# Four gated feed-forward layers and two attention-mixing layers over 256 tokens

A Trainium2 kernel in raw Bass, and a series of changes to it. Each change is traced through the code, then its result is given.

The kernel runs six phases, F0, M0, F1, F2, M1 and F3, over a residual `x` held in SBUF. The sync engine streams weights in numbered units into four `raw` slots; the scalar engine copies each unit into `w_hi`, and the vector engine subtracts to get `w_lo`. The tensor engine multiplies these F32R pairs in three products per tile (`three`) and accumulates in PSUM banks. In the mixers a static plan gives every transpose, score and head item a slot, and score tiles alternate between banks 4 and 5. Counting semaphores order the engines: `raw_in`, `hi_done`, `lo_done` and `unit_used` for the weights, and `scored`, `read_a` and `read_d` for the score banks.

## The inputs

The reference program's inputs, by name, type and shape:

~~~text
x: float32 [1, 256, 1024]
positions: int32 [1, 256]
ffn1_norm: float32 [1, 1024]
ffn1_w_gate: float32 [1, 1024, 2816]
ffn1_w_up: float32 [1, 1024, 2816]
ffn1_w_down: float32 [1, 2816, 1024]
mix_norm: float32 [1, 1024]
w_in: float32 [1, 1024, 5120]
b_gate: float32 [1, 2048]
w_branch_moba: float32 [1, 512, 1024]
w_branch_sb: float32 [1, 512, 1024]
w_out: float32 [1, 1024, 1024]
ffn2_norm: float32 [1, 1024]
ffn2_w_gate: float32 [1, 1024, 2816]
ffn2_w_up: float32 [1, 1024, 2816]
ffn2_w_down: float32 [1, 2816, 1024]
final_norm: float32 [1024]
ffn1_norm_2: float32 [1024]
ffn1_w_gate_2: float32 [1024, 2816]
ffn1_w_up_2: float32 [1024, 2816]
ffn1_w_down_2: float32 [2816, 1024]
mix_norm_2: float32 [1024]
w_in_2: float32 [1024, 4816]
b_forget_2: float32 [8]
fox_q_norm_2: float32 [64]
fox_k_norm_2: float32 [64]
dsa_q_norm_2: float32 [64]
dsa_k_norm_2: float32 [64]
rel_bias_2: float32 [32, 8]
w_branch_a_2: float32 [512, 1024]
w_branch_b_2: float32 [512, 1024]
w_out_2: float32 [1024, 1024]
ffn2_norm_2: float32 [1024]
ffn2_w_gate_2: float32 [1024, 2816]
ffn2_w_up_2: float32 [1024, 2816]
ffn2_w_down_2: float32 [2816, 1024]
~~~

## The kernel

This version passes the check below. Parts that the changes do not touch are left out, as marked.

~~~python
from contextlib import ExitStack
import concourse.bass as bass
from concourse import mybir
F32 = mybir.dt.float32
F32R = mybir.dt.float32r
I32 = mybir.dt.int32
ALU = mybir.AluOpType
ACT = mybir.ActivationFunctionType
AX_X = mybir.AxisListType.X
P = 128
SEQ = 256
DM = 1024
FF = 2816
HD = 64
NH = 8
HW = NH * HD
KC = DM // P
TT = SEQ // P
NB = 512
CH = 256
NCH = FF // CH
EPS = 1e-6
NEG = -1e30
TOPK = min(256, SEQ // 4)
SC = 384
SLOTS = 4
UNIT = 2048
DMAS = 2
FFN_UNITS = 2 * NCH + NCH
PROJ = 10
MIX_UNITS = 2 * PROJ + 4 + 4
BASE = {}
# ... lines 33 to 37 left out
UNITS = _n
TILES = {"F0": 0, "M0": 14, "F1": 30, "F2": 44, "M1": 58, "F3": 74}
FFN_OF = {"F0": 0, "F1": 1, "F2": 2, "F3": 3}
PREP_OF = {"F0": 0, "M0": 1, "F1": 2, "F2": 3, "M1": 4, "F3": 5}
NARROW = BASE["M1"] + 2
NW = 208
def steps_of(phase):
    b = BASE[phase]
    if phase[0] == "F":
        s = [[b + 2 * c, b + 2 * c + 1] for c in range(NCH)]
        d = b + 2 * NCH
        return s + [[u for u in (d + i, d + i + 1) if u < d + NCH] for i in range(0, NCH, 2)]
    return [[b + 2 * j, b + 2 * j + 1] for j in range(MIX_UNITS // 2)]
PHASES = ("F0", "M0", "F1", "F2", "M1", "F3")
STEPS = [(ph, i, us) for ph in PHASES for i, us in enumerate(steps_of(ph))]
def next_units(phase, i):
    n = next(k for k, s in enumerate(STEPS) if s[:2] == (phase, i)) + 1
    return STEPS[n][2] if n < len(STEPS) else []
def landed(u):
    n = sum(DMAS + (v in (NARROW, NARROW + 1)) for v in range(u % SLOTS, u + 1, SLOTS))
    return 16 * n
TY_AT = (38, 43)
def items_of(b):
    if b == 0:
        out = [(11, "TR", ("qa", 0)), (11, "TR", ("qa", 1)), (12, "TR", ("ka", 0)), (12, "TR", ("ka", 1))]
        out += [(t, "SM", ("moba", h)) for h, t in enumerate((14, 15, 17, 18, 19, 21, 22, 23))]
        out += [(20, "TR", ("qb", 0)), (20, "TR", ("qb", 1)), (24, "TR", ("kb", 0)), (24, "TR", ("kb", 1))]
        out += [(t, "SB", ("sb", h)) for h, t in enumerate((25, 27, 28, 30, 31, 33, 34, 36))]
        out += [(TY_AT[0], "TY", (0, 0)), (TY_AT[0] + 1, "TY", (0, 1)), (TY_AT[1], "TY", (1, 0)), (TY_AT[1], "TY", (1, 1))]
    else:
        out = [(6, "TR", ("iq", 0)), (7, "TR", ("iq", 1)), (11, "TR", ("kk", 0)), (11, "TR", ("kk", 1)),
               (13, "CU", ())]
        out += [(12 + h, "IX", h) for h in range(NH)]
        out += [(15, "TR", ("fq", 0)), (15, "TR", ("fq", 1)), (19, "TR", ("fk", 0)), (19, "TR", ("fk", 1))]
        out += [(t, "SM", ("fox", h)) for h, t in enumerate((21, 22, 23, 25, 26, 27, 28, 29))]
        out += [(29, "TR", ("dq", 0)), (30, "TR", ("dq", 1))]
        out += [(t, "SM", ("dsa", h)) for h, t in enumerate(range(32, 40))]
        out += [(TY_AT[0], "TY", (0, 0)), (TY_AT[0] + 1, "TY", (0, 1)), (TY_AT[1], "TY", (1, 0)), (TY_AT[1], "TY", (1, 1))]
    return sorted(out, key=lambda x: x[0])
class Item:
    pass
def plan():
    items, i, m, reads = {0: [], 1: []}, 0, 0, {"a": 0, "d": 0}
    ix = softs = sbs = 0
    flat = []
    for b in (0, 1):
        for slot, kind, what in items_of(b):
            it = Item()
            it.b, it.slot, it.kind, it.what, it.i, it.m = b, slot, kind, what, i, m
            it.reader = "a" if kind in ("TR", "IX") else "d"
            reads[it.reader] += 1
            it.read = reads[it.reader]
            if kind == "IX":
                it.ix = ix
                ix += 1
            if kind == "SM":
                it.softs = softs
                softs += 1
            if kind == "SB":
                it.sbs = sbs
                sbs += 1
            if kind in ("SM", "SB"):
                m += 1
            i += 1
            items[b].append(it)
            flat.append(it)
    return items, flat
ITEMS, FLAT = plan()
HEADS = [it for it in FLAT if it.kind in ("SM", "SB")]
SM_AT = dict(soft=1, turn=2, out=3, norm=4)
SB_AT = dict(clamp=1, keep=2, sum=3, weigh=4, out=5, norm=6)
LAST_SLOT = 48
INV_FREQ = [500000.0 ** (-k * 2.0 / 16) for k in range(8)]
C_ID, C_CAUSAL, C_PAST, C_ONE, C_LE, C_GE, C_ALL = 0, 128, 512, 896, 1024, 1152, 1280
def build(nc, a, out):
    ctx = ExitStack()
    with ctx:
        def sb(name, shape, dt=F32):
            return ctx.enter_context(nc.sbuf_tensor(name, shape, dt))
        def sem(name):
            return ctx.enter_context(nc.semaphore(name))
        bank = [ctx.enter_context(nc.psum_tensor(f"bank{i}", [P, NB], F32)) for i in range(8)]
# ... lines 120 to 131 left out
        with hid:
            hT_hi = hid.enter_context(nc.sbuf_tensor("hT_hi", [P, FF // P, SEQ], F32R))
            hT_lo = hid.enter_context(nc.sbuf_tensor("hT_lo", [P, FF // P, SEQ], F32R))
        mix = ctx.enter_context(ExitStack())
        def mb(name, shape, dt=F32):
            return mix.enter_context(nc.sbuf_tensor(name, shape, dt))
# ... lines 138 to 140 left out
        with turned_a:
            yT_a_hi, yT_a_lo = (turned_a.enter_context(nc.sbuf_tensor(n, [P, HW // P, SEQ], F32R))
# ... lines 143 to 149 left out
        with split_soft:
            soft_hi, soft_lo = ([split_soft.enter_context(nc.sbuf_tensor(f"{n}{i}", [P, SC], F32R)) for i in range(2)]
# ... lines 152 to 155 left out
        with late:
            kT_b = late.enter_context(nc.sbuf_tensor("kT_b", [P, HW // P, SEQ], F32))
            v_b = late.enter_context(nc.sbuf_tensor("v_b", [P, TT, HW], F32))
            tri_r = late.enter_context(nc.sbuf_tensor("tri_r", [P, 2 * P], F32R))
            b_row = [late.enter_context(nc.sbuf_tensor(f"b_row{i}", [P, NB], F32)) for i in range(2)]
# ... lines 161 to 170 left out
        def cols(n):
            at[0] += n
            return small[:, at[0] - n:at[0]]
# ... lines 174 to 197 left out
        onehot = gate[0:32, 1, 0:SC]
        gain_zf = gate[:, 1, 0:DM]
        tri_ge = gate[:, 1, DM:DM + P]
        lag_rows = gate[0:NH, 1, SC:2 * SC]
        raw_in = [sem(f"raw_in{i}") for i in range(SLOTS)]
        hi_done = sem("hi_done")
        lo_done = sem("lo_done")
        unit_used = sem("unit_used")
        tile_done = sem("tile_done")
        x_in = [sem("x_in0"), sem("x_in1")]
        ident_in = sem("ident_in")
        const_in = sem("const_in")
        gain_in = sem("gain_in")
        gained = sem("gained")
        x_turned = sem("x_turned")
        xT_hi_done = sem("xT_hi_done")
        xT_lo_done = sem("xT_lo_done")
        squared = sem("squared")
        rstd_done = sem("rstd_done")
# ... lines 217 to 273 left out
        bias_rows = nc.dram_tensor("bias_rows", [NH, P, SC], F32).ap()
# ... lines 275 to 283 left out
        GAIN_OF = {"F0": 0, "M0": 1, "F1": 2, "Z": 3, "F2": 4, "M1": 5, "F3": 6}
        Q_FFN = [(0, 0), (0, 1), (1, 0), (1, 1)]
        Q_MIX = [(0, 0), (1, 0), (0, 1), (1, 1)]
        PREV = dict(zip(PHASES[1:], PHASES))
        NEXT = dict(zip(PHASES, PHASES[1:]))
        EARLY = {"M0": 1, "F1": 2, "F2": 1, "M1": 1, "F3": 2}
        def quarters(ph):
            return Q_MIX if ph in ("F0", "F1", "F3") else Q_FFN
        def turn_banks(ph):
            return [4, 5, 6, 7] if ph in ("F0", "F1", "F3") else [0, 1, 6, 7]
        def acc_bank(ph, tt, n):
            return bank[2 + 2 * tt + n] if ph[0] == "F" else bank[2 * n + tt]
# ... lines 296 to 301 left out
            elif q % 2 == 0:
                eng.wait_ge(tile_done, TILES[ph] + PROJ + 4 + q // 2 + 1)
            else:
                eng.wait_ge(unit_used, BASE[ph] + MIX_UNITS - 2 + 2 * (q // 2))
        def wait_chunk(eng, ph, j, tt):
            if tt == 0:
                eng.wait_ge(tile_done, TILES[ph] + j + 1)
            else:
                eng.wait_ge(unit_used, BASE[ph] + 2 * j + 2)
        def head_bank(it):
            return bank[6 + it.m % 2]
        def rsqrt(eng, link, who, dst, src, n, mean):
            v, y, t = (z[:, 0:n] for z in newton[who])
            y0 = guess[who][:, 0:n]
            link(eng.tensor_scalar(v, src, mean, EPS, ALU.mult, ALU.add))
            link(eng.tensor_scalar(y0, v.bitcast(I32), -0.5, float(0x5F3759DF), ALU.mult, ALU.add))
            link(eng.tensor_scalar(v, v, -0.5, None, ALU.mult))
            y0 = y0.bitcast(F32)
            for k in range(3):
                y1 = dst if k == 2 else y
                link(eng.tensor_tensor(t, y0, y0, ALU.mult))
                link(eng.tensor_tensor(t, t, v, ALU.mult))
                if who == 0:
                    ins = eng.scalar_tensor_tensor(y1, t, 1.5, y0, ALU.add, ALU.mult)
                else:
                    link(eng.tensor_scalar(t, t, 1.5, None, ALU.add))
                    ins = eng.tensor_tensor(y1, t, y0, ALU.mult)
                if k < 2:
                    link(ins)
                y0 = y1
            return ins
        def head_norm(eng, link, who, src, dst, n):
            sums = (hss, hss_p)[who]
            tmp = gate[:, :, 3 * NB:3 * NB + n * HD]
# ... lines 336 to 354 left out
        MIX_IN = 16 * 10
        @block.sync
        def _(sp):
            def load_x(n):
                c = slice(n * NB, (n + 1) * NB)
                for tt in range(TT):
                    sp.dma_start(x[:, tt, c], a["x"][0, tt * P:(tt + 1) * P, c]).then_inc(x_in[n], 16)
            def free(u, i=0, k=0):
                if u >= SLOTS:
                    sp.wait_ge(lo_done, u + k * i - SLOTS + 1)
            def put(u, dst, src):
                sp.dma_start(dst, src).then_inc(raw_in[u % SLOTS], 16)
            def load_gate_up(f, c, hf, u, i=0, k=0):
                free(u, i, k)
                slot = raw[u % SLOTS][:].rearrange("p (k n) -> p k n", k=4)
                for s in range(2):
                    w = a[ffn_w[f][s]].rearrange("(k p) (c n) -> p k c n", p=P, n=CH)
                    put(u, slot[:, :, s * CH:(s + 1) * CH], w[:, 4 * hf:4 * hf + 4, c, :])
            def load_rows(w, u, r0, rows, c0, width):
                free(u)
                slot = raw[u % SLOTS][:, 0:rows * width].rearrange("p (k n) -> p k n", k=rows)
                w = w.rearrange("(k p) n -> p k n", p=P)
                h = rows // 2
                for s in range(2):
                    put(u, slot[:, s * h:(s + 1) * h, :], w[:, r0 + s * h:r0 + (s + 1) * h, c0:c0 + width])
            def load_narrow(u, hf):
                free(u)
                slot = raw[u % SLOTS][:, 0:4 * NW].rearrange("p (k n) -> p k n", k=4)
                w = a["w_in_2"].rearrange("(k p) n -> p k n", p=P)[:, 4 * hf:4 * hf + 4, :]
                put(u, slot[:, :, 0:8], w[:, :, 1536:1544])
                put(u, slot[:, :, 8:136], w[:, :, 2056:2184])
                put(u, slot[:, :, 136:208], w[:, :, 2696:2768])
            for ph in PHASES:
                u0 = BASE[ph]
                if ph[0] == "F":
                    f = FFN_OF[ph]
                    for c in range(1):
                        for hf in range(2):
                            load_gate_up(f, c, hf, u0 + 2 * c + hf)
                            if ph == "F0":
                                load_x(hf)
                    if ph == "F0":
                        load_gate_up(f, 1, 0, u0 + 2)
                        load_gate_up(f, 1, 1, u0 + 3)
                        load_gate_up(f, 2, 0, u0 + 4)
                        load_gate_up(f, 2, 1, u0 + 5)
                        first = 3
                    else:
                        first = 1
                    n = (NCH - first) // 2
# ... lines 405 to 424 left out
            for q, (tt, n) in enumerate(Q_FFN):
                sp.wait_ge(gained, 4 * 7 + q + 1)
                sp.dma_start(out[0, tt * P:(tt + 1) * P, n * NB:(n + 1) * NB],
                             x[:, tt, n * NB:(n + 1) * NB]).then_inc(stored, 16)
            sp.wait_ge(stored, 16 * 4)
        @block.gpsimd
        def _(pool):
# ... lines 432 to 443 left out
            pool.dma_start(lgt[0:32, 0:NH], a["rel_bias_2"]).then_inc(table_in, 16)
            pool.wait_ge(hi_done, 4)
            pool.dma_start(const[:, P:], a["consts"][:, P:C_GE]).then_inc(const_in, 16)
            for m in range(1, 7):
# ... lines 448 to 451 left out
                if m == 1:
                    pool.wait_ge(vrow_sb, 1)
                    pool.dma_start(bias_rows, lag_rows.rearrange("h (o c) -> h o c", o=1).to_broadcast([NH, P, SC]))\
                        .then_inc(vrow_out, 16)
                    pool.wait_ge(unit_used, BASE["F0"] + FFN_UNITS)
                    pool.dma_start(tri_ge, a["consts"][:, C_GE:]).then_inc(tri_in, 16)
                    for g in range(4):
# ... lines 459 to 474 left out
            def link(ins):
                chain[0] += 1
                ins.then_inc(pool_chain, 1)
                pool.wait_ge(pool_chain, chain[0])
# ... lines 479 to 481 left out
            for h in range(NH):
                if h >= 2:
                    pool.wait_ge(read_d, dsa[h - 2].read)
                pool.tensor_tensor(soft[h % 2][:, 0:P], sel[:, 0:P], toep[:, h, P:2 * P], ALU.add)
                pool.tensor_tensor(soft[h % 2][:, P:SC], sel[:, P:SC], toep[:, h, :], ALU.add).then_inc(bias_ready, 1)
        @block.scalar
        def _(act):
            chain = [0]
            def link(ins):
                chain[0] += 1
                ins.then_inc(act_chain, 1)
                act.wait_ge(act_chain, chain[0])
            def split_hi(u, i=0, k=0):
                n = 4 * NW if u in (NARROW, NARROW + 1) else UNIT
                act.wait_ge(raw_in[u % SLOTS], landed(u) + 16 * DMAS * (k // SLOTS) * i)
                if u >= SLOTS:
                    act.wait_ge(unit_used, u + k * i - SLOTS + 1)
                act.activation(w_hi[u % SLOTS][:, 0:n], raw[u % SLOTS][:, 0:n], ACT.Copy).then_inc(hi_done, 1)
            def turned_hi(ph, qs):
                for q in qs:
                    tt, n = quarters(ph)[q]
                    act.wait_ge(x_turned, 4 * PREP_OF[ph] + q + 1)
                    act.activation(xT_hi[:, 4 * n:4 * n + 4, tt * P:(tt + 1) * P],
                                   bank[turn_banks(ph)[q]][:].rearrange("p (k t) -> p k t", k=4),
                                   ACT.Copy).then_inc(xT_hi_done, 1)
            def square(g, after):
                for tt in range(TT):
                    act.wait_ge(gained, after[tt])
                    if 2 * g + tt > 0:
                        act.wait_ge(squared, 2 * g + tt)
                    act.activation(gate[:, 0, 0:DM], x[:, tt, :], ACT.Square,
                                   accum_out=ss[:, 2 * g + tt:2 * g + tt + 1]).then_inc(squared, 1)
# ... lines 514 to 529 left out
                    act.activation(gsil[tt], bank[2 * (c % 2) + tt][:, 0:CH], ACT.Silu,
                                   scale=rstd[:, 2 * g + tt:2 * g + tt + 1]).then_inc(silu_done, 1)
            def hidden_hi(ph, c, i=0):
                act.wait_ge(h_turned, NCH * FFN_OF[ph] + c + 2 * i + 1)
                act.activation(hT_hi[:, bass.ds(2 * c + 4 * i, 2), :],
                               bank[6 + c % 2][:].rearrange("p (k t) -> p k t", k=2), ACT.Copy).then_inc(hT_hi_done, 1)
            def ffn(ph):
                u0 = BASE[ph]
                if ph == "F0":
                    split_hi(u0)
                    turned_hi(ph, (0, 1))
                    split_hi(u0 + 1)
                    turned_hi(ph, (2, 3))
                else:
                    turned_hi(ph, range(4))
                split_hi(u0 + 2)
                squares(ph)
                split_hi(u0 + 3)
                act.wait_ge(rstd_done, GAIN_OF[ph] + 1)
                with act.Fori(0, (NCH - 1) // 2) as i:
                    for j in range(2):
                        silu(ph, j, i)
                        split_hi(u0 + 4 + 2 * j, i, 4)
                        hidden_hi(ph, j, i)
                        split_hi(u0 + 5 + 2 * j, i, 4)
                for s in range(NCH, NCH + 6):
                    us = next_units(ph, s)
                    if s == NCH:
                        silu(ph, NCH - 1)
                    for u in us[:1]:
                        split_hi(u)
                    if s == NCH:
                        hidden_hi(ph, NCH - 1)
                    for u in us[1:]:
                        split_hi(u)
                    if ph == "F0" and s == NCH + 1:
                        act.wait_ge(vrow_mm, 1)
                        act.activation(lag_rows, bank[1][0:NH, 0:SC], ACT.Copy).then_inc(vrow_sb, 1)
                    if ph == "F0" and s == NCH + 2:
                        act.wait_ge(ang_done, 1)
                        act.activation(sinr, sinr, ACT.Sin).then_inc(sin_done, 1)
                        act.activation(cosr, cosr, ACT.Sin).then_inc(sin_done, 1)
            def mixer(b):
                ph = ("M0", "M1")[b]
# ... lines 574 to 577 left out
                def r(tt):
                    return rstd[:, 2 * g + tt:2 * g + tt + 1]
                def evac(j):
                    def mv(dst, src, last=False):
                        ins = act.activation(dst, src, ACT.Copy, scale=r(tt))
                        if last:
                            ins.then_inc(evac_act, 1)
# ... lines 585 to 607 left out
                def gate_rows(j):
                    for tt in range(TT):
                        wait_chunk(act, ph, j, tt)
                        act.activation(gate[:, tt, (j - 6) * NB:(j - 5) * NB], bank[2 * (j % 2) + tt][:], ACT.Copy,
                                       scale=r(tt)).then_inc(gated, 1)
                def turn(it):
# ... lines 614 to 617 left out
                    S = bank[4 + it.i % 2]
                    t = slice(tt * P, (tt + 1) * P)
                    full = S[:].rearrange("p (k t) -> p k t", k=4)
                    if name == "cu":
                        act.activation(ncum_hi[:], S[0:NH, 0:SEQ], ACT.Copy, scale=-1.0).then_inc(cum_hi, 1)
                        return
                    elif name == "kk":
# ... lines 625 to 634 left out
                def exps(it):
                    act.wait_ge(maxed, it.softs + 1)
                    if it.m >= 2:
                        act.wait_ge(head_out if HEADS[it.m - 2].kind == "SB" else turned, it.m - 1)
                    k = 2 * (it.m % 8)
                    s, e = score[it.m % 2], prob[it.m % 2]
# ... lines 641 to 644 left out
                def copy_turned(it):
                    act.wait_ge(turned, it.m + 1)
                    if it.m >= 2:
                        act.wait_ge(head_out, it.m - 1)
                    act.activation(probT[it.m % 2][:], head_bank(it)[:, 0:SC], ACT.Copy).then_inc(copied, 1)
                def sb_softplus(it):
                    act.wait_ge(clamped, it.sbs + 1)
                    t = soft[it.m % 2]
                    link(act.activation(t[:], t[:], ACT.Exp))
                    act.activation(t[:], t[:], ACT.Ln, bias=1.0).then_inc(softplus, 1)
                def sb_weights(it):
                    act.wait_ge(weighed, it.sbs + 1)
                    e = prob[it.m % 2]
                    act.activation(e[:], e[:], ACT.Exp).then_inc(w_done, 1)
                def relu(it):
                    act.wait_ge(scored, it.i + 1)
                    if it.ix >= 2:
                        act.wait_ge(indexed, it.ix - 1)
                    act.activation(soft[it.ix % 2][:], bank[4 + it.i % 2][:, 0:SC], ACT.Relu,
                                   scale=HD ** -0.5).then_inc(read_a, 1)
                def y_turned(it):
                    br, tt = it.what
                    act.wait_ge(scored, it.i + 1)
                    if br == 1:
                        act.wait_ge(unit_used, BASE[ph] + 2 * PROJ)
                    act.activation(yT_hi[br][:, :, tt * P:(tt + 1) * P],
                                   bank[4 + it.i % 2][:].rearrange("p (k t) -> p k t", k=4),
                                   ACT.Copy).then_inc(y_hi, 1)
                for slot in range(LAST_SLOT):
                    j, q = divmod(slot, 4)
# ... lines 675 to 688 left out
                    if b == 0 and slot == 13:
                        act.wait_ge(tri_in, 16)
                        act.activation(tri_r[:, P:2 * P], ones, ACT.Copy)
                        act.activation(tri_r[:, 0:P], tri_ge, ACT.Copy).then_inc(tri_done, 1)
                    for it in ITEMS[b]:
                        if slot - it.slot == 1 and it.kind in ("TR", "CU"):
# ... lines 695 to 703 left out
                        if it.kind == "SB" and d == SB_AT["weigh"]:
                            sb_weights(it)
                        if it.kind == "SB" and d == SB_AT["clamp"]:
                            sb_softplus(it)
                    if slot in (41, 42, 44, 45):
                        if slot == 41:
                            act.wait_ge(gated if b == 1 else evac_dve, 8)
                        g_rows = gate[:, (slot - 1) % 2 if slot < 44 else slot % 2, (slot // 44) * DM:(slot // 44 + 1) * DM]
                        act.activation(g_rows, g_rows, ACT.Sigmoid).then_inc(sigmoid, 1)
                    if slot == 40:
                        act.preload_act_table_set("sigmoid_and_others")
                    if slot == 45:
                        act.preload_act_table_set("silu_and_others")
                late_units = next_units(ph, 12)
                for q, (tt, n) in enumerate(Q_MIX):
                    act.wait_ge(m_turned, 4 * b + q + 1)
                    act.activation(xT_hi[:, 4 * n:4 * n + 4, tt * P:(tt + 1) * P],
                                   bank[4 + q][:].rearrange("p (k t) -> p k t", k=4), ACT.Copy).then_inc(mT_hi, 1)
                    if tt == 1:
                        split_hi(late_units[n])
                for u in next_units(ph, 13):
                    split_hi(u)
            act.preload_act_table_set("silu_and_others")
            act.dma_start(gain[0][:, 0:NB], a[gains[0]][0:NB].partition_broadcast(P)).then_inc(x_in[0], 16)
            act.dma_start(ident, a["consts"][:, 0:P]).then_inc(ident_in, 16)
            act.dma_start(gain[0][:, NB:], a[gains[0]][NB:].partition_broadcast(P)).then_inc(x_in[1], 16)
            ffn("F0")
            mixer(0)
            ffn("F1")
            ffn("F2")
            mixer(1)
            ffn("F3")
        @block.vector
        def _(dve):
            chain = [0]
            def link(ins):
                chain[0] += 1
                ins.then_inc(dve_chain, 1)
                dve.wait_ge(dve_chain, chain[0])
            def split_lo(u, i=0, k=0):
                n = 4 * NW if u in (NARROW, NARROW + 1) else UNIT
                dve.wait_ge(hi_done, u + k * i + 1)
                s = u % SLOTS
                dve.tensor_tensor(w_lo[s][:, 0:n], raw[s][:, 0:n], w_hi[s][:, 0:n], ALU.subtract).then_inc(lo_done, 1)
            def residual(ph, q):
                prev = PREV.get(ph)
# ... lines 750 to 758 left out
            def turned_lo(ph, q):
                tt, n = quarters(ph)[q]
                dve.wait_ge(xT_hi_done, 4 * PREP_OF[ph] + q + 1)
                t = slice(tt * P, (tt + 1) * P)
                dve.tensor_tensor(xT_lo[:, 4 * n:4 * n + 4, t],
                                  bank[turn_banks(ph)[q]][:].rearrange("p (k t) -> p k t", k=4),
                                  xT_hi[:, 4 * n:4 * n + 4, t], ALU.subtract).then_inc(xT_lo_done, 1)
            def seam(ph):
                g = GAIN_OF[ph]
                if g:
                    dve.wait_ge(gain_in, 16 * g)
                if ph == "F2":
                    link(dve.tensor_tensor(gain_zf, gain[1][:], gain[0][:], ALU.mult))
                if ph == "F0":
                    for h in range(2):
                        split_lo(h)
                        turned_lo(ph, 2 * h)
                        turned_lo(ph, 2 * h + 1)
                    return
                order = ("r0", "r1", "r2", "l0", "l1", "r3", "l2", "l3") if quarters(ph) == Q_MIX else \
                        ("r0", "r1", "l0", "r2", "l1", "r3", "l2", "l3")
                for what in order:
                    (residual if what[0] == "r" else turned_lo)(ph, int(what[1]))
            def rms(g):
                dve.wait_ge(squared, 2 * (g + 1))
                rsqrt(dve, link, 0, rstd[:, 2 * g:2 * g + 2], ss[:, 2 * g:2 * g + 2], 2, 1.0 / DM).then_inc(rstd_done, 1)
                dve.wait_ge(rstd_done, g + 1)
# ... lines 786 to 799 left out
            def scale_x():
                for tt in range(TT):
                    ins = dve.tensor_scalar(x[:, tt, :], x[:, tt, :], rstd[:, 6 + tt:7 + tt], None, ALU.mult)
                link(ins)
# ... lines 804 to 810 left out
            def hidden_lo(ph, c, i=0):
                dve.wait_ge(hT_hi_done, NCH * FFN_OF[ph] + c + 2 * i + 1)
                k = bass.ds(2 * c + 4 * i, 2)
                dve.tensor_tensor(hT_lo[:, k, :], bank[6 + c % 2][:].rearrange("p (k t) -> p k t", k=2),
                                  hT_hi[:, k, :], ALU.subtract).then_inc(hT_lo_done, 1)
            def ffn(ph):
                u0 = BASE[ph]
                seam(ph)
                split_lo(u0 + 2)
                if ph == "F2":
                    two_norms()
                else:
                    rms(GAIN_OF[ph])
                split_lo(u0 + 3)
                with dve.Fori(0, (NCH - 1) // 2) as i:
                    for j in range(2):
                        hidden(ph, j, i)
                        split_lo(u0 + 4 + 2 * j, i, 4)
                        hidden_lo(ph, j, i)
                        split_lo(u0 + 5 + 2 * j, i, 4)
                for s in range(NCH, NCH + 6):
                    us = next_units(ph, s)
                    if s == NCH:
                        hidden(ph, NCH - 1)
                    for u in us[:1]:
                        split_lo(u)
                    if s == NCH:
                        hidden_lo(ph, NCH - 1)
                    for u in us[1:]:
                        split_lo(u)
                    if ph == "F0" and s == NCH + 1:
                        angles()
                    if ph == "F2" and s == NCH + 1:
                        scale_x()
            def angles():
                dve.wait_ge(pos_in, 32)
                dve.wait_ge(freq_set, 1)
                link(dve.tensor_copy(posf, posi))
                for tt in range(TT):
                    ins = dve.tensor_scalar(sinr[:, 8 * tt:8 * tt + 8], freq, posf[:, tt:tt + 1], None, ALU.mult)
                link(ins)
                link(dve.tensor_scalar(ki, sinr, 0.15915494309189535, None, ALU.mult))
                link(dve.tensor_copy(cosr, ki))
                for part in (-6.28125, -0.0019350051879882812, -3.0199159819567953e-07):
                    link(dve.scalar_tensor_tensor(sinr, cosr, part, sinr, ALU.mult, ALU.add))
                link(dve.tensor_scalar(sinr, sinr, 3.1415925, -3.1415925, ALU.min, ALU.max))
                link(dve.scalar_tensor_tensor(cosr, sinr, -1.0, sinr, ALU.mult, ALU.max))
                dve.tensor_scalar(cosr, cosr, -1.0, 1.5707963267948966, ALU.mult, ALU.add).then_inc(ang_done, 1)
            def mixer(b):
                ph = ("M0", "M1")[b]
                g = GAIN_OF[ph]
                u0 = BASE[ph]
# ... lines 863 to 881 left out
                def norm_rows(c0, evacs):
                    dve.wait_ge(evac_act, evacs)
                    v = xg[:, :, c0:c0 + HW]
                    head_norm(dve, link, 0, v, v, NH).then_inc(rows_ready, 1)
                def narrow():
# ... lines 887 to 894 left out
                    link(ins)
                    dve.scalar_tensor_tensor(lgt, lgf, -1.0, lgf, ALU.mult, ALU.max).then_inc(logf, 1)
                    dve.tensor_scalar(hg[:, 0:1], hg[:, 0:1], HD ** -0.5, None, ALU.mult)
                    link(dve.tensor_scalar(hg[:, 2:3], hg[:, 2:3], HD ** -0.5, None, ALU.mult))
                def log_f():
                    dve.wait_ge(lnf, 1)
                    dve.scalar_tensor_tensor(lgf, lgf, 0.0, lgt, ALU.min, ALU.subtract).then_inc(rows_ready, 1)
                def gate_rows(j):
                    for tt in range(TT):
# ... lines 904 to 909 left out
                def soften(it):
                    dve.wait_ge(scored, it.i + 1)
                    if it.softs >= 2:
                        dve.wait_ge(exped, it.softs - 1)
                    S, s = bank[4 + it.i % 2], score[it.m % 2]
                    kind, h = it.what
# ... lines 916 to 922 left out
                    link(dve.tensor_reduce(rowmax[:, k + 1:k + 2], s[:, P:SC], AX_X, ALU.max))
                    dve.tensor_scalar(rowmax[:, k:k + 2], rowmax[:, k:k + 2], -1.0, None, ALU.mult).then_inc(maxed, 1)
                def finish_head(it):
                    br = 0 if it.what[0] in ("moba", "fox") else 1
                    h = it.what[1]
                    O = head_bank(it)[:, SC:NB]
                    c = slice(h * HD, (h + 1) * HD)
                    if it.kind == "SM":
                        k = 2 * (it.m % 8)
                        dve.wait_ge(exped, it.softs + 1)
                        link(dve.reciprocal(rowinv[:, k:k + 2], rowsum[:, k:k + 2]))
                        dve.wait_ge(head_out, it.m + 1)
                        dve.tensor_scalar(y[br][:, 0, c], O[:, 0:HD], rowinv[:, k:k + 1], None, ALU.mult)
                        dve.tensor_scalar(y[br][:, 1, c], O[:, HD:P], rowinv[:, k + 1:k + 2], None, ALU.mult)\
                            .then_inc(head_read, 1)
                    else:
                        dve.wait_ge(head_out, it.m + 1)
                        dve.tensor_copy(y[br][:, :, c], O.rearrange("p (t d) -> p t d", t=TT)).then_inc(head_read, 1)
                def sb_clamp(it):
                    dve.wait_ge(scored, it.i + 1)
                    if HEADS[it.m - 2].kind == "SM":
                        dve.wait_ge(exped, HEADS[it.m - 2].softs + 1)
                    else:
                        dve.wait_ge(weighed, it.sbs - 1)
                    s = score[it.m % 2]
                    dve.tensor_tensor(s[:], bank[4 + it.i % 2][:, 0:SC], past, ALU.add).then_inc(read_d, 1)
                    dve.wait_ge(read_d, it.read)
                    dve.tensor_scalar(soft[it.m % 2][:], s[:], 30.0, None, ALU.min).then_inc(clamped, 1)
                def sb_keep(it):
                    dve.wait_ge(softplus, it.sbs + 1)
                    k = it.m % 2
                    t, hi, lo = soft[k], soft_hi[k], soft_lo[k]
                    link(dve.tensor_tensor(t[:], score[k][:], t[:], ALU.max))
                    dve.wait_ge(head_out if HEADS[it.m - 2].kind == "SM" else turned, it.m - 1)
                    link(dve.tensor_copy(hi[:], t[:]))
                    dve.tensor_tensor(lo[:], t[:], hi[:], ALU.subtract).then_inc(kept, 1)
                def sb_weigh(it):
                    dve.wait_ge(turned, it.m + 1)
                    dve.wait_ge(head_out, it.m - 1)
                    dve.tensor_tensor(prob[it.m % 2][:], score[it.m % 2][:], head_bank(it)[:, 0:SC], ALU.subtract)\
                        .then_inc(weighed, 1)
                def accumulate(it):
                    h = it.what
                    dve.wait_ge(read_a, it.read)
                    for tt, c in ((0, slice(0, P)), (1, slice(P, SC))):
# ... lines 968 to 973 left out
                    ins.then_inc(indexed, 1)
                    dve.wait_ge(indexed, it.ix + 1)
                    if h == NH - 1:
                        link(dve.tensor_tensor(index, index, causal, ALU.add))
# ... lines 978 to 999 left out
                def cum_lo(it):
                    dve.wait_ge(cum_hi, 1)
                    dve.scalar_tensor_tensor(ncum_lo[:], bank[4 + it.i % 2][0:NH, 0:SEQ], -1.0, ncum_hi[:],
                                             ALU.mult, ALU.subtract).then_inc(read_d, 1)
                def y_turned(it):
                    br, tt = it.what
                    dve.wait_ge(y_hi, 4 * b + 2 * br + tt + 1)
                    t = slice(tt * P, (tt + 1) * P)
                    dve.tensor_tensor(yT_lo[br][:, :, t], bank[4 + it.i % 2][:].rearrange("p (k t) -> p k t", k=4),
                                      yT_hi[br][:, :, t], ALU.subtract).then_inc(read_d, 1)
                def merge(br, qs=range(4)):
                    for q in qs:
# ... lines 1012 to 1074 left out
                def merged_lo(q):
                    tt, n = Q_MIX[q]
                    dve.wait_ge(mT_hi, 4 * b + q + 1)
                    t = slice(tt * P, (tt + 1) * P)
                    dve.tensor_tensor(xT_lo[:, 4 * n:4 * n + 4, t],
                                      bank[4 + q][:].rearrange("p (k t) -> p k t", k=4),
                                      xT_hi[:, 4 * n:4 * n + 4, t], ALU.subtract).then_inc(mT_lo, 1)
                split_lo(u0 + 24)
                merged_lo(0)
# ... lines 1084 to 1104 left out
        def _(pe):
            def three(dst, st, hi, lo, mhi, mlo, start, stop):
                pe.matmul(dst, st(hi), mhi, start=start, stop=False)
                pe.matmul(dst, st(hi), mlo, start=False, stop=False)
                return pe.matmul(dst, st(lo), mhi, start=False, stop=stop)
            def rows(u, width, k4, col=0, n=NB):
                o = k4 * width + col
                return w_hi[u % SLOTS][:, o:o + n], w_lo[u % SLOTS][:, o:o + n]
            def four(u, tt, dst, k0, first, last, n=NB, hi=xT_hi, lo=xT_lo):
                for k4 in range(4):
                    mh, ml = rows(u, n, k4, 0, n)
                    m = three(dst, lambda z, k=k0 + k4: z[:, k, tt * P:(tt + 1) * P], hi, lo, mh, ml,
                              first and k4 == 0, last and k4 == 3)
                return m
# ... lines 1119 to 1144 left out
            def chunk_tile(ph, c, hf, tt, i=0):
                m = four(BASE[ph] + 2 * c + hf, tt, bank[2 * (c % 2) + tt][:], 4 * hf, hf == 0, hf == 1)
                if tt == 1:
                    m.then_inc(unit_used, 1)
                elif hf == 1:
                    m.then_inc(tile_done, 1)
            def first_chunk(ph, tt, hf):
                pe.wait_ge(lo_done, BASE[ph] + hf + 1)
                pe.wait_ge(xT_lo_done, 4 * PREP_OF[ph] + quarters(ph).index((tt, hf)) + 1)
                chunk_tile(ph, 0, hf, tt)
            def chunk(ph, c, hf, i=0):
                pe.wait_ge(lo_done, BASE[ph] + 2 * c + hf + 1 + 4 * i)
                for tt in range(TT):
                    chunk_tile(ph, c, hf, tt, i)
# ... lines 1159 to 1165 left out
            def ffn(ph):
                begin(ph, lambda tt, hf: first_chunk(ph, tt, hf))
                with pe.Fori(0, (NCH - 1) // 2) as i:
                    for j in range(2):
                        chunk(ph, 1 + j, 0, i)
                        turn_hidden(ph, j, i)
                        chunk(ph, 1 + j, 1, i)
                for d in range(NCH):
                    u = BASE[ph] + 2 * NCH + d
                    pe.wait_ge(lo_done, u + 1)
                    pe.wait_ge(hT_lo_done, NCH * FFN_OF[ph] + d + 1)
                    for q, (tt, n) in enumerate(Q_FFN):
                        if d == NCH - 1 and q == 3 and ph in NEXT:
                            turn_x(NEXT[ph], 0)
                        for k in range(2):
                            mh, ml = rows(u, DM, k, n * NB)
                            m = three(acc_bank(ph, tt, n)[:], lambda z: z[:, 2 * d + k, tt * P:(tt + 1) * P],
                                      hT_hi, hT_lo, mh, ml, d == 0 and k == 0, d == NCH - 1 and k == 1)
                        if d == NCH - 1 and q < 3:
                            m.then_inc(tile_done, 1)
                    m.then_inc(unit_used, 1)
                    if d == 0:
                        turn_hidden(ph, NCH - 1)
                    if ph == "F0" and d == 1:
                        pe.wait_ge(table_in, 32)
                        pe.matmul(bank[1][0:NH, 0:SC], lgt[0:32, 0:NH], onehot, start=True, stop=True)\
                            .then_inc(vrow_mm, 1)
            def mixer(b):
# ... lines 1194 to 1198 left out
                def score_bank(it):
                    if it.i >= 2:
                        was = FLAT[it.i - 2]
                        pe.wait_ge(read_sem(was), was.read)
                    return bank[4 + it.i % 2]
                def read_sem(was):
                    return read_d if was.reader == "d" else read_a
                def turn(it):
# ... lines 1207 to 1221 left out
                    S = score_bank(it)
# ... lines 1223 to 1244 left out
                def scores(it):
# ... lines 1246 to 1248 left out
                    S = score_bank(it)
# ... lines 1250 to 1265 left out
                def turn_free(it):
                    if it.m >= 2:
                        pe.wait_ge(head_read, it.m - 1)
                    return head_bank(it)
                def turn_probs(it):
                    pe.wait_ge(exped, it.softs + 1)
                    B = turn_free(it)
                    for k in range(3):
                        ins = pe.transpose(B[:, k * P:(k + 1) * P], prob[it.m % 2][:, k * P:(k + 1) * P], ident)
                    ins.then_inc(turned, 1)
                def sb_sum(it):
                    pe.wait_ge(tri_done, 1)
                    pe.wait_ge(kept, it.sbs + 1)
                    B = turn_free(it)
# ... lines 1280 to 1285 left out
                def head(it):
# ... lines 1287 to 1293 left out
                    O = head_bank(it)[:, SC:NB]
# ... lines 1295 to 1297 left out
                def y_turn(it):
# ... lines 1299 to 1301 left out
                    S = score_bank(it)
# ... lines 1303 to 1397 left out
def lag_buckets(n_buckets, max_distance, lags):
    import numpy as np
    exact = n_buckets // 2
    rel = np.maximum(lags, 1).astype(np.float32)
    large = exact + (np.log(rel / np.float32(exact)) / np.float32(np.log(max_distance / exact))
                     * np.float32(n_buckets - exact)).astype(np.int32)
    return np.where(lags < exact, lags, np.minimum(large, n_buckets - 1))
# ... lines 1405 to 1417 left out
def kernel(**inputs):
# ... lines 1419 to 1425 left out
    for name, v in {**inputs, **shape_only}.items():
# ... lines 1427 to 1430 left out
        aps[name] = nc.dram_tensor("in_" + name, v.shape, mybir.dt.from_np(v.dtype), kind="ExternalInput").ap()
    o = nc.dram_tensor("result", (1, SEQ, DM), F32, kind="ExternalOutput").ap()
# ... lines 1433 to 1436 left out
~~~

## The check

Each version is built for the chip and then run in the instruction-level simulator with its race detector on. The run must end, and the outputs must be finite and agree with the reference within bounds. A version can fail by a data race (a PSUM bank conflict among them), a semaphore race, a deadlock, NaN or inf, wrong values, a read of memory that it has not written, or a refusal by the build. The simulator fills memory that was never written with NaN and refuses most reads of bytes that still belong to an earlier tile.

## Change 1, to the kernel above

~~~diff
--- before.py
+++ after.py
@@ -55,7 +55,7 @@
     return STEPS[n][2] if n < len(STEPS) else []
 def landed(u):
     n = sum(DMAS + (v in (NARROW, NARROW + 1)) for v in range(u % SLOTS, u + 1, SLOTS))
-    return 16 * n
+    return 16 * (n - (u % SLOTS == 0))
 TY_AT = (38, 43)
 def items_of(b):
     if b == 0:
@@ -204,6 +204,8 @@
         lo_done = sem("lo_done")
         unit_used = sem("unit_used")
         tile_done = sem("tile_done")
+        first_half = sem("first_half")
+        first_half_hi = sem("first_half_hi")
         x_in = [sem("x_in0"), sem("x_in1")]
         ident_in = sem("ident_in")
         const_in = sem("const_in")
@@ -308,6 +310,10 @@
                 eng.wait_ge(tile_done, TILES[ph] + j + 1)
             else:
                 eng.wait_ge(unit_used, BASE[ph] + 2 * j + 2)
+        def gate_half(t):
+            return t[:].rearrange("p (k n) -> p k n", k=4)[:, :, 0:CH]
+        def up_half(t):
+            return t[:].rearrange("p (k n) -> p k n", k=4)[:, :, CH:2 * CH]
         def head_bank(it):
             return bank[6 + it.m % 2]
         def rsqrt(eng, link, who, dst, src, n, mean):
@@ -362,14 +368,15 @@
             def free(u, i=0, k=0):
                 if u >= SLOTS:
                     sp.wait_ge(lo_done, u + k * i - SLOTS + 1)
-            def put(u, dst, src):
-                sp.dma_start(dst, src).then_inc(raw_in[u % SLOTS], 16)
+            def put(u, dst, src, signal=None):
+                sp.dma_start(dst, src).then_inc(signal or raw_in[u % SLOTS], 16)
             def load_gate_up(f, c, hf, u, i=0, k=0):
                 free(u, i, k)
                 slot = raw[u % SLOTS][:].rearrange("p (k n) -> p k n", k=4)
                 for s in range(2):
                     w = a[ffn_w[f][s]].rearrange("(k p) (c n) -> p k c n", p=P, n=CH)
-                    put(u, slot[:, :, s * CH:(s + 1) * CH], w[:, 4 * hf:4 * hf + 4, c, :])
+                    put(u, slot[:, :, s * CH:(s + 1) * CH], w[:, 4 * hf:4 * hf + 4, c, :],
+                        first_half if u == 0 and s == 0 else None)
             def load_rows(w, u, r0, rows, c0, width):
                 free(u)
                 slot = raw[u % SLOTS][:, 0:rows * width].rearrange("p (k n) -> p k n", k=rows)
@@ -390,9 +397,11 @@
                     f = FFN_OF[ph]
                     for c in range(1):
                         for hf in range(2):
+                            if ph == "F0" and hf == 0:
+                                load_x(0)
                             load_gate_up(f, c, hf, u0 + 2 * c + hf)
-                            if ph == "F0":
-                                load_x(hf)
+                            if ph == "F0" and hf == 0:
+                                load_x(1)
                     if ph == "F0":
                         load_gate_up(f, 1, 0, u0 + 2)
                         load_gate_up(f, 1, 1, u0 + 3)
~~~

The change moves the completion signal of unit 0's gate half from `raw_in[0]` to a new semaphore `first_half`, lowers `landed` by 16 for slot 0, adds half-view helpers and reorders the `load_x` calls. Two things are to be checked: whether `split_hi(0)` reads `raw[0]` only after both halves have landed, and whether `landed(u)` equals the increments `raw_in[0]` receives for every later unit of slot 0.

`load_gate_up` issues unit 0's halves from the sync engine: `s == 0` signals `first_half`, then `s == 1` signals `raw_in[0]`. `landed(0)` is 16 * (2 - 1) = 16, so `split_hi(0)` waits for the second transfer alone before it copies 2048 columns. Both transfers have 128 partitions as the slowest dimension on each side. By the Trainium skill's DMA page each is therefore spread over all 16 engines, and an engine's semaphore increment is a strongly ordered write that lands only after every earlier write from that engine. All 16 increments of the up half thus follow the gate half's data, and the wait covers both halves.

`put` sends every other transfer of slot 0 to `raw_in[0]`. Unit 0 adds 16 and units 4 and 8 add 32 each, giving totals of 16, 48 and 80; `landed` yields 16 * 1, 16 * 3 and 16 * 5. Inside the loops `16 * DMAS * (k // SLOTS) * i` adds 32 per trip, one unit's two transfers. `load_x(0)` and `load_x(1)` still run once each, so the `x_in` totals are unchanged.

Verdict: it passes the check.

Result: the version passed the check.

## Change 2, to the kernel above

~~~diff
--- before.py
+++ after.py
@@ -78,15 +78,18 @@
     pass
 def plan():
     items, i, m, reads = {0: [], 1: []}, 0, 0, {"a": 0, "d": 0}
-    ix = softs = sbs = 0
+    turned = ix = softs = sbs = 0
     flat = []
     for b in (0, 1):
         for slot, kind, what in items_of(b):
             it = Item()
             it.b, it.slot, it.kind, it.what, it.i, it.m = b, slot, kind, what, i, m
-            it.reader = "a" if kind in ("TR", "IX") else "d"
+            it.reader = "a" if kind in ("TR", "IX", "CU") else "d"
             reads[it.reader] += 1
             it.read = reads[it.reader]
+            if kind in ("TR", "CU"):
+                turned += 1
+                it.turned = turned
             if kind == "IX":
                 it.ix = ix
                 ix += 1
@@ -104,6 +107,8 @@
     return items, flat
 ITEMS, FLAT = plan()
 HEADS = [it for it in FLAT if it.kind in ("SM", "SB")]
+def turned_after(b, name):
+    return max(it.turned for it in ITEMS[b] if it.kind in ("TR", "CU") and (it.what[:1] or ("cu",))[0] == name)
 SM_AT = dict(soft=1, turn=2, out=3, norm=4)
 SB_AT = dict(clamp=1, keep=2, sum=3, weigh=4, out=5, norm=6)
 LAST_SLOT = 48
~~~

The change marks the `CU` item as read by the scalar engine in `plan`, numbers the `TR` and `CU` items, and adds the helper `turned_after`. Two things are to be checked: whether the `read` counts in `plan` match the increments that `read_a` and `read_d` receive, and whether `score_bank`'s wait on a `CU` item holds until `cum_lo` has read the bank.

In `plan`, `CU` is item 33: 28 items precede it in block 0, then four transposes and `IX` head 0. Its reader is now "a", so it takes scalar read 14, and `IX` head 1 takes 15. On the scalar engine the "cu" branch of `turn` raises `cum_hi` and returns without touching `read_a`; `cum_lo`, on the vector engine, raises `read_d`. So `CU` is numbered on a semaphore that it never raises. Every later scalar number is one too high and every later vector number one too low.

Item 33 uses `bank[4 + it.i % 2]`, bank 5, and so does item 35, `IX` head 2. For item 35, `score_bank` picks `read_a` and waits for 14. The fourteenth increment comes from `relu` of `IX` head 1, which reads bank 4. `cum_lo` waits only for `cum_hi`, and nothing in that `relu` waits for `cum_lo`. The tensor engine may therefore write head 2's scores into bank 5 while the vector engine still reads it. The shifted numbers of items after 35 matter only later, so this unordered pair is met first.

Verdict: it fails with a data race.

Result: the version failed with a data race.

~~~text
PsumBankConflict: PSUM bank conflict (core 0): DVE READ(bank5) and the earlier PE WRITE(bank5) both use PSUM bank 5, partitions 0-31, and nothing orders them: the earlier instruction is PE instruction #3662 and engine DVE is only synchronized with PE instructions through #3646. Two engines may not access one 2048-byte PSUM bank within the same 32-partition quadrant at the same time, reads included and whether or not their bytes overlap (here partitions 0-127 on PE and 0-7 on DVE): the bank is one single-ported RAM per partition and the hardware does not arbitrate. On trn2 the NEFF runs to completion and NRT reports TRAINIUM_NC_ERROR_TYPE_PSUM_COLLISION (NRT_EXEC_COMPLETED_WITH_ERR, code 1004), a colliding read can return corrupted data and a colliding Activation or DVE write is mostly dropped; measured for every pairing of a PE write, an Activation read or write and a DVE read or write in one block, clean across quadrants and across banks. Order the two with a semaphore wait, or put them on different banks. (neuron-cc's scheduler fences such pairs, in a pass concourse does not run; Tile serializes the accesses to each PSUM bank.)
[cut]
~~~

## Change 3, on top of change 1

~~~diff
--- before.py
+++ after.py
@@ -545,7 +545,10 @@
             def ffn(ph):
                 u0 = BASE[ph]
                 if ph == "F0":
-                    split_hi(u0)
+                    act.wait_ge(first_half, 16)
+                    act.activation(gate_half(w_hi[0]), gate_half(raw[0]), ACT.Copy).then_inc(first_half_hi, 1)
+                    act.wait_ge(raw_in[0], landed(0))
+                    act.activation(up_half(w_hi[0]), up_half(raw[0]), ACT.Copy).then_inc(hi_done, 1)
                     turned_hi(ph, (0, 1))
                     split_hi(u0 + 1)
                     turned_hi(ph, (2, 3))
@@ -780,7 +783,14 @@
                     link(dve.tensor_tensor(gain_zf, gain[1][:], gain[0][:], ALU.mult))
                 if ph == "F0":
                     for h in range(2):
-                        split_lo(h)
+                        if h == 0:
+                            dve.wait_ge(first_half_hi, 1)
+                            dve.tensor_tensor(gate_half(w_lo[0]), gate_half(raw[0]), gate_half(w_hi[0]), ALU.subtract)
+                            dve.wait_ge(hi_done, 1)
+                            dve.tensor_tensor(up_half(w_lo[0]), up_half(raw[0]), up_half(w_hi[0]), ALU.subtract)\
+                                .then_inc(lo_done, 1)
+                        else:
+                            split_lo(1)
                         turned_lo(ph, 2 * h)
                         turned_lo(ph, 2 * h + 1)
                     return
~~~

The change splits unit 0 into `w_hi[0]` and `w_lo[0]` in gate and up halves, with `first_half_hi` between the scalar and vector engines for the gate half. Two things are to be checked: whether `first_half` at 16 and `raw_in[0]` at `landed(0)` cover the halves of `raw[0]` read after them, and whether `lo_done` at 1 means that both halves of `w_lo[0]` are written.

For unit 0, `put` with `s == 0` writes columns 0 to 255 of each 512-column row and adds 16 to `first_half`. With `s == 1` it writes columns 256 to 511 and adds 16 to `raw_in[0]`. `gate_half` and `up_half` select the same columns. No other transfer feeds `first_half`, and the next one into slot 0, unit 4, waits in `free` for `lo_done` at 1. `landed(0)` is 16 * (2 - 1) = 16, so each wait equals what its own half delivers. Each scalar copy reads landed bytes, and neither wait can starve.

The vector engine subtracts the gate half after `first_half_hi` 1 and the up half after `hi_done` 1; each is raised by the copy that wrote that half of `w_hi[0]`. For unit 0, `lo_done` rises only with the second subtraction. The Trainium skill's PSUM page gives VectorE a strict FIFO queue and completion-time updates, so the first subtraction is finished too. At `lo_done` 1 the tensor engine's `first_chunk` finds both halves of `w_lo[0]`, and unit 4 may overwrite `raw[0]`. Each count still rises once for unit 0.

Verdict: it passes the check.

Result: the version passed the check.
